# A change to a kernel

A Trainium2 kernel in raw Bass. Each change is traced through the code before it is run; then its result is given, and at the end why.

## The inputs

From the reference program:

~~~python
D_MODEL = 1024
BATCH = 1
SEQ = 512
DEPTH = 4
N_MIXERS = 3
EXPAND = 2
D_INNER = EXPAND * D_MODEL
CONF_KERNEL = 31
SHORT_KERNEL = 3
FOX_HEADS = 16
FOX_HEAD_DIM = D_INNER // FOX_HEADS
Q_BLOCK = 128
NORM_EPS = 1e-6
N_A = (DEPTH + 2) // 3
N_B = (DEPTH + 1) // 3
N_C = DEPTH // 3
DEPTH_2 = 1
HEAD_DIM = 64
N_HEADS_A = 8
N_IDX_HEADS = 8
IDX_DIM = 32
TOPK_TOKENS = 256
N_HEADS_B = 8
N_KV_GROUPS_B = 2
HEADS_PER_GROUP = N_HEADS_B // N_KV_GROUPS_B
CMP_BLOCK = 32
CMP_STRIDE = 16
CMP_HIDDEN = 128
SLC_BLOCK = 64
N_SLC_BLOCKS = 16
WINDOW = 512
FORCED_SCORE = 1.0e4
N_BUCKETS = 32
MAX_DISTANCE = 128
D_FF = 4 * D_MODEL
Q_BLOCK_A = 128
Q_BLOCK_B = 64
EPS = 1e-6
W_QA = N_HEADS_A * HEAD_DIM
W_KA = HEAD_DIM
W_VA = HEAD_DIM
W_QI = N_IDX_HEADS * IDX_DIM
W_KI = IDX_DIM
W_WI = N_IDX_HEADS
W_QB = N_HEADS_B * HEAD_DIM
W_KVB = 6 * N_KV_GROUPS_B * HEAD_DIM
W_GB = 3 * N_HEADS_B
W_GATE = 2 * D_MODEL
_drawn_inputs = setup_inputs
def setup_inputs(seed=0):
    out = dict(first_inputs(seed))
    for name, value in second_inputs(seed + 1).items():
        if name != "x":
            out[name + "_2"] = value
    return out
def setup_inputs(seed=0):
    import zlib
    import numpy as np
    out = dict(_drawn_inputs(seed))
    spreads = {}
    factors = {'a_conv_b': 3.935,
     'a_ln_b': 7.112,
     'b_q_norm': 3.692,
     'b_k_norm': 4.119,
     'norm_mix_2': 5.909,
     'cmp_pe_k_2': 8.0,
     'cmp_pe_v_2': 4.081,
     'norm_mlp_2': 3.504,
     'norm_final_2': 2.719}
    for name, (base, spread) in spreads.items():
        noise = np.random.default_rng([zlib.crc32(name.encode()), seed]).standard_normal(out[name].shape)
        drawn = base * np.exp(spread * noise) if base else spread * noise
        out[name] = __import__('jax').numpy.asarray(drawn.astype(out[name].dtype))
    for name, factor in factors.items():
        out[name] = (out[name] * factor).astype(out[name].dtype)
    return out
~~~

## The kernel

This version passes the check below. Parts that the changes do not touch are left out, as marked.

~~~python
from contextlib import ExitStack
import numpy as np
import concourse.bass as bass
from concourse import mybir
ALU = mybir.AluOpType
ACT = mybir.ActivationFunctionType
F32 = mybir.dt.float32
F32R = mybir.dt.float32r
P = 128
T = 512
NB = T // P
D = 1024
# ... lines 13 to 22 left out
OFF = [0, 128, 384, 768]
class Signal:
    def __init__(self, sem):
        self.sem, self.n, self.at = sem, 0, {}
# ... lines 27 to 29 left out
    def then_inc(self, signal, *key, by=1):
        if self.ins is not None:
            self.ins.then_inc(signal.sem, by)
            return
        assert key not in signal.at, key
        signal.n += by
        signal.at[key] = signal.n
class Engine:
    def __init__(self, e):
        self.e, self.seen = e, {}
    def wait_ge(self, signal, *key):
        if self.e is not None and self.seen.get(signal, 0) < signal.at[key]:
            self.seen[signal] = signal.at[key]
            self.e.wait_ge(signal.sem, signal.at[key])
    def mm(self, o, l, r, first, last):
        return Op(None if self.e is None else self.e.matmul(o, l, r, start=first, stop=last, skip_group_check=True))
    def turn(self, o, i, identity):
        return Op(None if self.e is None else self.e.transpose(o, i, identity))
    def act(self, o, i, f, **kw):
        return Op(None if self.e is None else self.e.activation(o, i, f, **kw))
    def tt(self, o, a, b, op):
        return Op(None if self.e is None else self.e.tensor_tensor(o, a, b, op))
    def ts(self, o, a, s1, s2, op0, op1=None):
        if op1 is None:
            return Op(None if self.e is None else self.e.tensor_scalar(o, a, s1, None, op0))
        return Op(None if self.e is None else self.e.tensor_scalar(o, a, s1, s2, op0, op1))
    def stt(self, o, a, s, b, op0, op1):
        return Op(None if self.e is None else self.e.scalar_tensor_tensor(o, a, s, b, op0, op1))
    def copy(self, o, i):
        return Op(None if self.e is None else self.e.tensor_copy(o, i))
# ... lines 60 to 62 left out
        return Op(None if self.e is None else self.e.affine_select(out=o, in_=o, compare_op=op, fill=fill, base=0, pattern=pattern,
                                                  channel_multiplier=step))
    def reciprocal(self, o, i):
        return Op(None if self.e is None else self.e.reciprocal(o, i))
# ... lines 67 to 76 left out
    def ttr(self, o, a, b, scale, start, op0, op1, acc):
        return Op(None if self.e is None else self.e.tensor_tensor_reduce(o, a, b, scale, start, op0, op1, acc))
    def dma(self, o, i):
        return Op(None if self.e is None else self.e.dma_start(o, i))
def build_program(nc, x, a_norm, a_w_in, a_conv_w, a_conv_b, a_ln_g, a_ln_b, a_w_out, b_norm,
# ... lines 82 to 85 left out
    with ctx:
# ... lines 87 to 94 left out
        WR = sb("WR", 2 * 2048)
# ... lines 96 to 99 left out
        identr = sb("identr", P, F32R)
        caus = sb("caus", P)
        MR = sb("MR", 1280, F32R)
        ident = sb("ident", P)
# ... lines 104 to 111 left out
        HT = sb("HT", 2 * T)
        SQ = sb("SQ", 2 * T)
        DG = sb("DG", 2 * T)
        AR = sb("AR", 21600)
        banks = [ctx.enter_context(nc.psum_tensor(f"ps{i}", [P, T], F32)) for i in range(8)]
        def t3(ap, a):
            return ap.rearrange("p (a b) -> p a b", a=a)
# ... lines 119 to 126 left out
        RB, RB2 = halfs(HT)
        SQS, DGS = halfs(SQ), halfs(DG)
        small_of, small_at = {}, [0]
        def small(n, *key):
            if key not in small_of:
                if small_at[0] + n > 512:
                    small_at[0] = 0
                small_of[key] = SM[:, small_at[0]:small_at[0] + n]
                small_at[0] += n
            return small_of[key]
# ... lines 137 to 146 left out
        for name, _, n in VA_ROWS:
            va[name] = VA[:, NVA:NVA + n]
            NVA += n
        for n, (name, _) in enumerate(VB_ROWS):
# ... lines 151 to 205 left out
        for i in range(8):
            cols(w2in, (2240 + 256 * i, 256), used=(s_g, "gate", 2 * i + 1))
# ... lines 208 to 215 left out
        def chunk_width(i):
            kind, _, what, _ = specs[i]
            if kind == "in":
                return sum(n for _, n in what)
            return sum(n for _, n in what[0]) if kind == "deep" else 512
# ... lines 221 to 231 left out
        w_landed = [sig("w_landed0"), sig("w_landed1")]
        w_hi, w_lo = sig("w_hi"), sig("w_lo")
        def load_chunk(sp, i):
            kind, w, what, _ = specs[i]
            slot = WR[:, (i % 2) * 2048:(i % 2 + 1) * 2048]
# ... lines 237 to 242 stand in the diff
                if kind == "deep":
                    src = src[:, what[1]:what[1] + 4, :]
                o = 0
                for n, (c0, width) in enumerate(runs):
                    sp.dma(dst[:, :, o:o + width], src[:, :, c0:c0 + width]).then_inc(
                        w_landed[i % 2], i, n - len(runs), by=16)
                    o += width
            elif kind == "out":
                sp.dma(slot.rearrange("p (k c) -> p k c", k=2), src[:, what:what + 2, :]).then_inc(
                    w_landed[i % 2], i, -1, by=16)
            else:
                sp.dma(slot.rearrange("p (k c) -> p k c", k=4), src[:, :, what:what + 512]).then_inc(
                    w_landed[i % 2], i, -1, by=16)
        def split_hi(act, i):
            if i < len(specs):
                for n, (r, h) in enumerate(zip(halves(WR, i), halves(WH, i))):
# ... lines 259 to 261 left out
                    act.act(h, r, ACT.Copy).then_inc(w_hi, i, n)
        def split_lo(pool, i):
            if i < len(specs):
                for n, (r, h, l) in enumerate(zip(halves(WR, i), halves(WH, i), halves(WL, i))):
                    pool.wait_ge(w_hi, i, n)
                    pool.tt(l, r, h, ALU.subtract).then_inc(w_lo, i, n)
# ... lines 268 to 270 left out
        def gemm(pe, i, half, o, gen):
            pe.wait_ge(w_lo, i, half)
# ... lines 273 to 279 left out
        def gemm_tokens(pe, i, part, tb, o, gen):
            sl = slice(tb * P, (tb + 1) * P)
            for n in range(2):
                pe.wait_ge(w_lo, i, n)
# ... lines 284 to 292 left out
        def rsqrt_vector(dve, name, src, n, scale):
            v, s, y, a, b, c, r = (small(n, name, i) for i in range(7))
            dve.ts(v, src, scale, EPS, ALU.mult, ALU.add).then_inc(rs_dve, name, "v")
            dve.wait_ge(rs_act, name)
            dve.reciprocal(y, s).then_inc(rs_dve, name, "y")
# ... lines 298 to 422 left out
        def project_tensor(pe, p, first):
            nk, c0 = TILES[p], first
            def add(k, n):
# ... lines 426 to 480 left out
        def setup_sync(sp):
# ... lines 482 to 491 left out
            for j in range(2):
                rows = a_conv_w[j].rearrange("k (t p) -> (k t) p", p=P)
# ... lines 494 to 803 left out
        def conv_scalar(act, j, at):
# ... lines 805 to 814 left out
            for i in at["start"]:
# ... lines 816 to 819 left out
                if POOL_TAPS[i] == PAD:
                    act.act(acc_of(i), U[i][:, PAD:], ACT.Identity, scale=conv_w(j, PAD, i),
                            bias=a_vec("conv_b", j, i)).then_inc(a_prod, j, i, "start")
# ... lines 823 to 1235 left out
        def layer_b_scalar(act):
# ... lines 1237 to 1257 left out
            for h in range(18):
# ... lines 1259 to 1275 left out
                if 1 <= h <= 16:
                    for i in range(NB):
                        act.wait_ge(b_ttr, h - 1, i)
                        act.act(BP[i], BP[i], ACT.Exp, scale=-1.0, bias=small(1, "b_max", h - 1, i),
                                accum_out=small(4, "b_sum", h - 1)[:, i:i + 1]).then_inc(b_exp, h - 1, i)
# ... lines 1281 to 1396 left out
        def layer_c_scalar(act):
            for i in range(KE):
# ... lines 1399 to 1406 left out
                act.act(CY[i], CU[i % 2][:, 2:], ACT.Copy, scale=va["c_conv"][:, 32 + i:33 + i]).then_inc(c_y, i)
# ... lines 1408 to 1426 left out
        s_row, s_tokv, s_gate, s_fix = sig("s_row"), sig("s_tokv"), sig("s_gate"), sig("s_fix")
        s_i, s_relu, s_acc, s_top, s_mask = (sig(n) for n in ("s_i", "s_relu", "s_acc", "s_top", "s_mask"))
        s_w1 = [sig("s_w1k"), sig("s_w1v")]
        s_w2, s_tab = sig("s_w2"), [sig("s_tab_b"), sig("s_tab_a0"), sig("s_tab_a1")]
        s_pe, s_pek, s_c, s_cst, s_gelu, s_ck = (sig(n) for n in ("s_pe", "s_pek", "s_c", "s_cst", "s_gelu", "s_ck"))
        s_cs, s_cp, s_cexp, s_ct, s_cev = (sig(n) for n in ("s_cs", "s_cp", "s_cexp", "s_ct", "s_cev"))
        u_s, u_ttr, u_exp, u_sh, u_t, u_ev = (sig(n) for n in ("u_s", "u_ttr", "u_exp", "u_sh", "u_t", "u_ev"))
        u_w, u_o, s_step = sig("u_w"), sig("u_o"), sig("s_step")
# ... lines 1435 to 1437 left out
        def take(n):
            taken[0] += n
            return ar(taken[0] - n, n)
        BIAS = take(8 * T)
        QA, QB = [take(T) for _ in range(4)], [take(T) for _ in range(4)]
        KA = take(T)
        KS, KW = [take(T) for _ in range(2)], [take(T) for _ in range(2)]
        VAA, VS, VW = take(NB * 64), take(NB * P), take(NB * P)
        S = take(1280)
        PC, PCT = take(NB * 256), take(2 * T)
        CK, CV = take(64), take(P)
        W2K, W2V = take(128), take(64)
# ... lines 1450 to 1457 stand in the diff
        RL = [take(T) for _ in range(2)]
        PES = [take(P) for _ in range(2)]
        W1 = [BIAS[:, i * 2048:(i + 1) * 2048] for i in range(2)]
        KC, VC = PC, PCT
        GT = [ar((16 + n) * T) for n in range(16)]
        MIX = [BIAS[:, n * T:(n + 1) * T] for n in range(8)]
        G3 = G.rearrange("p (b k) -> p k b", b=NB)
# ... lines 1465 to 1489 stand in the diff
                at, pp = IDX.index((i, h)), 32 * (h % 4)
                if at >= 2:
                    pe.wait_ge(s_relu, at - 2)
                else:
                    pe.wait_ge(s_tokv, 2 + at, 4)
                pe.wait_ge(s_row, "qi", h // 4)
                pe.wait_ge(s_row, "ki")
                pe.mm(banks[6 + h % 2][:, 0:n], QI[h // 4][pp:pp + 32, i * P:(i + 1) * P], KI[pp:pp + 32, 0:n],
# ... lines 1498 to 1506 left out
        def index_vector(dve, i, heads):
            n = (i + 1) * P
            acc = S[:, OFF[i]:OFF[i] + n]
            for h in heads:
                at, w = IDX.index((i, h)), WI[:, i * 8 + h:i * 8 + h + 1]
                dve.wait_ge(s_relu, at)
                if h == 0:
                    dve.wait_ge(s_tokv, i, 0)
                    dve.ts(acc, RL[at % 2][:, 0:n], w, None, ALU.mult).then_inc(s_acc, at)
                else:
                    dve.wait_ge(s_acc, at - 1)
                    dve.stt(acc, RL[at % 2][:, 0:n], w, acc, ALU.mult, ALU.add).then_inc(s_acc, at)
        def index_gpsimd(pool, i):
            pool.wait_ge(s_acc, IDX.index((i, 7)))
            a = S[:, OFF[i] + i * P:OFF[i] + (i + 1) * P]
            pool.select(a, ALU.is_ge, -3e38, [[-1, P]], 1).then_inc(s_fix, i)
# ... lines 1523 to 1525 left out
        BEST = best_steps(1, 2) + best_steps(3)
        def best_vector(dve, at, count, end):
            while count and at[0] < end:
                what, i, turn = BEST[at[0]]
                at[0] += 1
                count -= 1
                acc = S[:, OFF[i]:OFF[i] + (i + 1) * P]
                m = M8[:, 16 * i + 8 * (turn % 2):16 * i + 8 * (turn % 2) + 8]
                if what == "max":
                    if turn:
                        dve.wait_ge(s_top, "replace", i, turn - 1)
                    else:
                        dve.wait_ge(s_fix, i)
                    dve.max(m, acc).then_inc(s_top, what, i, turn)
                elif what == "replace":
                    dve.wait_ge(s_top, "max", i, turn)
                    dve.match_replace(acc, m, acc, -3.4e38).then_inc(s_top, what, i, turn)
                else:
                    dve.wait_ge(s_top, "replace", i, 15)
                    dve.ts(MR[:, OFF[i]:OFF[i] + (i + 1) * P], acc, -3.3e38, NEG, ALU.is_gt, ALU.mult).then_inc(
                        s_mask, i)
# ... lines 1547 to 1574 left out
        def compress_rest_scalar(act, n, *dst):
            for at, (g, o) in enumerate(dst):
# ... lines 1577 to 1579 left out
                act.act(o, banks[4][:, g * 31:g * 31 + 31], ACT.Gelu_apprx_tanh, bias=small(1, "cst", n)).then_inc(
                    s_gelu, n, at)
        def compressed_tensor(pe, i):
            pe.wait_ge(s_ck, 1)
            pe.wait_ge(s_row, "qb", 3)
            ncmp = 8 * i + 7
            for h in range(8):
# ... lines 1587 to 1589 left out
                elif h < 2 and i >= 2:
                    pe.wait_ge(s_cp, i - 2, h)
# ... lines 1592 to 1596 left out
        def compressed_vector(dve, i):
            ncmp, pc = 8 * i + 7, compressed_probs(i)
            c0 = 128 * i + 96
            bias = t3(BIAS, 8)[:, :, c0 - 16 * (ncmp - 1):c0 + 1:16][:, :, ::-1]
            mx, sm, rv = (small(8, "cmp", n, i) for n in range(3))
            dve.wait_ge(s_cs, i)
            dve.wait_ge(s_tab[0])
            dve.wait_ge(consts, "s_zero", 2)
            for half in range(2):
                bl = banks[4 + 2 * (i % 2) + half][:, 0:128].rearrange("p (h c) -> p h c", h=4)[:, :, 0:ncmp]
                dve.tt(pc[:, half::2, :], bl, bias[:, half::2, :], ALU.add).then_inc(s_cp, i, half)
            dve.wait_ge(s_cp, i, 1)
            dve.reduce(mx, pc, ALU.max).then_inc(s_cp, i, 2)
            dve.wait_ge(s_cp, i, 2)
            dve.ts(mx, mx, -1e29, None, ALU.max).then_inc(s_cp, i, 3)
            dve.wait_ge(s_cp, i, 3)
            dve.tt(pc, pc, mx.unsqueeze(2).broadcast_to([P, 8, ncmp]), ALU.subtract).then_inc(s_cp, i, 4)
            dve.wait_ge(s_cexp, i)
            dve.reduce(sm, pc, ALU.add).then_inc(s_cp, i, 5)
            dve.wait_ge(s_cp, i, 5)
            dve.ts(sm, sm, 1e-30, None, ALU.max).then_inc(s_cp, i, 6)
            dve.wait_ge(s_cp, i, 6)
            dve.reciprocal(rv, sm).then_inc(s_cp, i, 7)
            dve.wait_ge(s_cp, i, 7)
            dve.wait_ge(s_gate, "g")
            dve.tt(rv, rv, G[:, i * 24:i * 24 + 8], ALU.mult).then_inc(s_cp, i, 8)
            dve.wait_ge(s_cp, i, 8)
            dve.tt(pc, pc, rv.unsqueeze(2).broadcast_to([P, 8, ncmp]), ALU.mult).then_inc(s_cp, i, 9)
        def compressed_scalar(act, i):
            act.wait_ge(s_cp, i, 4)
            act.act(compressed_probs(i), compressed_probs(i), ACT.Exp).then_inc(s_cexp, i)
        def turned_tensor(pe, i):
            b = banks[(2, 3, 6, 7)[i]]
            pe.wait_ge(s_cp, i, 9)
            if i < 2:
                pe.wait_ge(s_row, "kk", i, 3)
            else:
                pe.wait_ge(s_cp, 3, i - 2)
            for g in range(2):
                op = pe.turn(b[:, g * P:(g + 1) * P], PC[:, i * 256 + g * P:i * 256 + (g + 1) * P], ident[:, :])
            op.then_inc(s_ct, i)
        def turned_scalar(act, i):
            act.wait_ge(s_ct, i)
# ... lines 1640 to 1725 stand in the diff
            for half in range(2):
                pe.wait_ge(x_new, 3, half)
                gemm(pe, CS0, half, banks[half][:, :], gen).then_inc(s_g, "qi", half)
            pe.wait_ge(x_new, 3, 4)
            rms_tensor(pe, 4, banks[4], SQUARES[4])
# ... lines 1731 to 1742 left out
            pe.wait_ge(s_row, "ka")
            gemm(pe, C_KV, 0, banks[2][:, :], gen).then_inc(s_g, "kv", 0)
            pe.wait_ge(s_row, "ki")
            gemm(pe, C_KV, 1, banks[3][:, :], gen).then_inc(s_g, "kv", 1)
            index_tensor(pe, 1, range(4))
            pe.wait_ge(s_row, "kv", 0, 3)
# ... lines 1749 to 1751 left out
            pe.wait_ge(s_row, "kv", 1, 3)
# ... lines 1753 to 1755 left out
            pe.wait_ge(s_row, "qi", 0)
# ... lines 1757 to 1759 left out
            pe.wait_ge(s_row, "qi", 1)
# ... lines 1761 to 1763 left out
            pe.wait_ge(s_row, "qb", 0)
# ... lines 1765 to 1768 left out
            pe.mm(banks[4][:, 0:64], W2K, HK, True, True).then_inc(s_c, "k")
            pe.wait_ge(s_cst, 1)
            for g in range(2):
                op = pe.mm(banks[5][:, g * 64:(g + 1) * 64], HV[:, g * 128:(g + 1) * 128], W2V, g == 0, True)
            op.then_inc(s_c, "v")
            index_tensor(pe, 3, range(4, 8))
            pe.wait_ge(s_row, "qb", 1)
            gemm(pe, C_QB + 1, 1, banks[1][:, :], gen).then_inc(s_g, "qb", 3)
            for j in range(2):
                for half in range(2):
                    pe.wait_ge(s_row, "qa" if j else "qb", half if j else 2 + half)
                    gemm(pe, C_QA + j, half, banks[half][:, :], gen).then_inc(s_g, "qa", 2 * j + half)
                    if half == 0:
                        if j:
                            turned_tensor(pe, 0)
# ... lines 1784 to 1820 stand in the diff
                    continue
                wh, wl = halves(WH, i)[half], halves(WL, i)[half]
                pe.wait_ge(w_lo, i, half)
                for k in range(8):
                    pe.mm(o, wh[:, k, :], hs(HH, k), k == 0, False)
                    pe.mm(o, wh[:, k, :], hs(HL, k), False, False)
                    pe.mm(o, wl[:, k, :], hs(HH, k), False, k == 7).then_inc(s_g, *(("step", k) if k < 7 else ("gate", n)))
            for quad in range(2):
                for br in range(2):
                    i = C_BR + 2 * quad + br
                    for n in range(4):
                        half, cc, b = n // 2, (n % 2) * P, banks[4 * br + n][:, :]
                        if quad:
                            pe.wait_ge(s_br_v, 0, br, n)
# ... lines 1835 to 1843 stand in the diff
                            pe.wait_ge(s_olv if s % 2 else s_olp, s)
                            wh, wl = halves(WH, i)[half][:, k, cc:cc + P], halves(WL, i)[half][:, k, cc:cc + P]
                            pe.mm(b, wh, hs(HH, s), k == 0, False)
                            pe.mm(b, wl, hs(HH, s), False, False)
                            op = pe.mm(b, wh, hs(HL, s), False, k == 3)
                        op.then_inc(s_br, quad, br, n)
            project_tensor(pe, 4, FIRST_F - 4)
        def rows_vector(dve, o, b, *key):
            dve.wait_ge(s_g, *GEMM_OF[key])
            dve.wait_ge(rb_made, 4)
            dve.tt(o, b[:, :], RB, ALU.mult).then_inc(s_row, *key)
        GEMM_OF = {("qi", 0): ("qi", 0), ("qi", 1): ("qi", 1), ("ka",): ("ka", 0), ("ki",): ("ka", 1)}
        def keys_vector(dve, half, o, b):
            for g in range(2):
                r = slice(64 * g, 64 * g + 64)
                dve.wait_ge(s_g, "kv", half)
                dve.tt(o[0:64, g * T:(g + 1) * T], b[r, :], RB[r, :], ALU.mult).then_inc(s_row, "kv", half, 2 * g)
                dve.tt(o[64:128, g * T:(g + 1) * T - 1], b[r, 1:T], RB[r, 1:T], ALU.mult).then_inc(
                    s_row, "kv", half, 2 * g + 1)
        def twice_vector(dve, half, o, b):
            for g in range(2):
                r = slice(64 * g, 64 * g + 64)
                for side in range(2):
                    dve.wait_ge(s_g, "kk", half)
                    dve.tt(o[g][64 * side:64 * side + 64, :], b[r, :], RB[r, :], ALU.mult).then_inc(
                        s_row, "kk", half, 2 * g + side)
        def queries_vector(dve, name, n, o):
            dve.wait_ge(s_g, name, n)
            dve.wait_ge(r_sum, 4)
            dve.stt(o, banks[n % 2][:, :], 0.125, RB, ALU.mult, ALU.mult).then_inc(s_row, name, n)
        def second_vector(dve):
# ... lines 1875 to 1880 left out
            for tb in range(NB):
                b, r = banks[4 + tb], RT[:, tb:tb + 1]
                dve.wait_ge(s_tok, 1, tb)
                dve.ts(WI[:, tb * 8:(tb + 1) * 8], b[:, 344:352], r, 8 ** -0.5 * 32 ** -0.5, ALU.mult, ALU.mult).then_inc(
                    s_tokv, tb, 0)
                dve.ts(VS[:, tb * P:(tb + 1) * P], b[:, 0:128], r, None, ALU.mult).then_inc(s_tokv, tb, 1)
                dve.ts(VW[:, tb * P:(tb + 1) * P], b[:, 128:256], r, None, ALU.mult).then_inc(s_tokv, tb, 2)
                dve.ts(G[:, tb * 24:(tb + 1) * 24], b[:, 256:280], r, None, ALU.mult).then_inc(s_tokv, tb, 3)
                dve.ts(VAA[:, tb * 64:(tb + 1) * 64], b[:, 280:344], r, None, ALU.mult).then_inc(s_tokv, tb, 4)
# ... lines 1890 to 1892 left out
            twice_vector(dve, 0, KS, banks[2])
            compress_vector(dve, 0)
            index_vector(dve, 1, range(4, 8))
            twice_vector(dve, 1, KW, banks[3])
            compress_rest_vector(dve, 0)
            index_vector(dve, 2, range(4))
            queries_vector(dve, "qb", 0, QB[0])
            compress_vector(dve, 1)
            index_vector(dve, 2, range(4, 8))
            queries_vector(dve, "qb", 1, QB[1])
            best_vector(dve, at, 6, 66)
            compress_rest_vector(dve, 1)
            index_vector(dve, 3, range(4))
            queries_vector(dve, "qb", 2, QB[2])
            best_vector(dve, at, 8, 66)
            dve.wait_ge(s_c, "k")
            dve.copy(CK, banks[4][:, 0:64]).then_inc(s_ck, 0)
            dve.wait_ge(s_c, "v")
            dve.copy(CV, banks[5][:, 0:128]).then_inc(s_ck, 1)
            index_vector(dve, 3, range(4, 8))
            queries_vector(dve, "qb", 3, QB[3])
            best_vector(dve, at, 8, 66)
            for j in range(2):
                for half in range(2):
                    queries_vector(dve, "qa", 2 * j + half, QA[2 * j + half])
                    best_vector(dve, at, (12, 12, 8, 0)[2 * j + half], len(BEST))
# ... lines 1919 to 1939 stand in the diff
                    for s in range(1, 8, 2):
# ... lines 1941 to 1947 stand in the diff
                    for n in range(4):
                        gt = GT[8 * br + 4 * quad + n]
                        dve.wait_ge(s_br, quad, br, n)
                        dve.wait_ge(s_gs, 8 * br + 4 * quad + n)
                        dve.tt(gt, banks[4 * br + n][:, :], gt, ALU.mult).then_inc(s_br_v, quad, br, n)
# ... lines 1953 to 1956 left out
        def second_scalar(act):
# ... lines 1958 to 1974 left out
            compress_rest_scalar(act, 1, *((g, HV[:, g * 128 + r * 32:g * 128 + r * 32 + 31])
# ... lines 1976 to 1979 left out
            for j in range(2):
                split_hi(act, C_QA + j + 1)
                if j:
                    turned_scalar(act, 0)
# ... lines 1984 to 2015 stand in the diff
            for n in range(4):
                split_hi(act, C_BR + n + 1)
            for k in range(KD):
                act.wait_ge(s_mix, k)
# ... lines 2020 to 2024 left out
        def table_gpsimd(pool, n, h0, first, count):
            src = bass.AP(scratch.tensor, (h0 + first) * NDIST, [[1, P], [NDIST, count], [1, T]])
            pool.wait_ge(bias_out)
            pool.dma(t3(BIAS, 8)[:, first:first + count, :], src).then_inc(s_tab[n], by=16)
        def second_gpsimd(pool):
# ... lines 2030 to 2034 left out
            for n, (w, pe_) in enumerate(((w1_k, pe_k), (w1_v, pe_v))):
                pool.dma(t3(W1[n], 16), w[0].rearrange("(l p) n -> p l n", p=P)).then_inc(s_w1[n], 0, by=16)
# ... lines 2037 to 2041 left out
            pool.memset(HV, 0.0).then_inc(consts, "s_zero", 1)
# ... lines 2043 to 2049 left out
            pool.wait_ge(s_c, 1, "rest")
            table_gpsimd(pool, 0, 8, 0, 8)
            pool.memset(PC, 0.0).then_inc(consts, "s_zero", 2)
            split_lo(pool, C_QB + 2)
            index_gpsimd(pool, 3)
# ... lines 2055 to 2061 stand in the diff
                split_lo(pool, C_GATE + n + 1)
            for s in range(0, 8, 2):
                pool.wait_ge(s_ohi, s)
                pool.tt(hs(HL, s), (QA + QB)[s], hs(HH, s), ALU.subtract).then_inc(s_olp, s)
            for n in range(4):
                split_lo(pool, C_BR + n + 1)
                if n % 2:
                    for m in range(4):
# ... lines 2070 to 2072 left out
                        pool.tt(MIX[k], GT[k], GT[8 + k], ALU.add).then_inc(s_mix, k)
# ... lines 2074 to 2095 left out
        def feed_forward_vector(dve):
            rms_vector(dve, 5, banks[6], 1)
            for n in range(32):
                dve.wait_ge(f_relu, n)
                dve.wait_ge(rb2_made, 5)
                dve.tt(FH[n], FR[n % 2], RB2, ALU.mult).then_inc(f_v, n, 0)
# ... lines 2102 to 2167 left out
        def sync_program(e):
            sp = Engine(e)
# ... lines 2170 to 2223 left out
        def _(eng):
            sync_program(eng)
        @block.tensor
        def _(eng):
            tensor_program(eng)
        @block.vector
        def _(eng):
            vector_program(eng)
        @block.scalar
        def _(eng):
            scalar_program(eng)
        @block.gpsimd
        def _(eng):
# ... lines 2237 to 2241 left out
def kernel(**inputs):
# ... lines 2243 to 2246 left out
    for name in _INS:
        a = np.ascontiguousarray(inputs[name])
        arrays[f"in_{name}"] = a
        args.append(nc.dram_tensor(f"in_{name}", a.shape, mybir.dt.from_np(a.dtype), kind="ExternalInput").ap())
    onehot = np.zeros((33, NDIST), np.float32)
    ends = BUCKET_AT[1:] + [NDIST]
    for n, (first, end) in enumerate(zip(BUCKET_AT, ends)):
# ... lines 2254 to 2256 left out
    args.append(nc.dram_tensor("in_onehot", onehot.shape, mybir.dt.float32, kind="ExternalInput").ap())
    args.append(nc.dram_tensor("out_y", (1, T, D), mybir.dt.float32, kind="ExternalOutput").ap())
# ... lines 2259 to 2261 left out
~~~

## The check

Each version is built for the chip and then run in the instruction-level simulator with its race detector on. The run must end, and the outputs must be finite and agree with the reference within bounds. A version can fail by a data race, a semaphore race, a deadlock, NaN or inf, wrong values, a read of memory that it has not written, or a refusal by the build. The simulator fills memory that was never written with NaN and refuses most reads of bytes that still belong to an earlier tile.

## Change 1, to the kernel above

~~~diff
--- before.py
+++ after.py
@@ -237,6 +237,8 @@
             src = w.rearrange("(k p) n -> p k n", p=P)
             if i >= 2:
                 sp.wait_ge(w_lo, i - 2, len(halves(WR, i - 2)) - 1)
+            if i == C_GATE + 2:
+                sp.wait_ge(u_t, 11, 0, 1)
             if kind in ("in", "deep"):
                 dst = slot.rearrange("p (k c) -> p k c", k=8 if kind == "in" else 4)
                 runs = what if kind == "in" else what[0]
@@ -1450,8 +1452,8 @@
         WI, G = take(NB * 8), take(NB * 24)
         HK, HV, PEK, M8 = take(64), take(256), take(64), take(64)
         over = taken[0]
-        SPT = take(1280)
-        SP = [take((i % 4 + 1) * P) for i in range(12)]
+        SPT = [take(1280) for _ in range(2)]
+        SETS = [[[take((i + 1) * P) for i in range(NB)] for _ in range(2)]]
         taken[0] = over
         QI = [take(T) for _ in range(2)]
         KI = take(T)
@@ -1465,25 +1467,35 @@
         CS0 = FIRST_S
         C_KV, C_KK, C_QB, C_QA, C_GATE, C_BR = CS0 + 4, CS0 + 5, CS0 + 6, CS0 + 8, CS0 + 10, CS0 + 18
         IDX = [(1, h) for h in range(8)] + [(2, h) for h in range(8)] + [(3, h) for h in range(8)]
-        class Unit:
+        def scattered(tile, second):
+            return [tile[:, 896:1024], second, tile[:, 512:896], tile[:, 0:512]]
+        SETS.append([scattered(SQ, RB2[:, 0:256]), scattered(DG, RB2[:, 256:512])])
+        W_FREE = WR[:, (C_GATE % 2) * 2048:(C_GATE % 2) * 2048 + 1280]
+        SETS.append([scattered(PC, HV), [W_FREE[:, OFF[i]:OFF[i] + (i + 1) * P] for i in range(NB)]])
+        T_OFF = [256, 0, 384, 768]
+        class Pair:
             def __init__(self, n):
-                self.n, self.h = n, n // 2 if n < 16 else n - 16
-                self.branch = n % 2 if n < 16 else 2
-                g, self.row = self.h // 4, 64 * (self.h % 2)
-                rows = slice(self.row, self.row + 64)
-                q = (QB if n < 16 else QA)[self.h // 2]
-                self.q = self.out = q[rows, :]
-                self.k = KA[rows, :] if n >= 16 else (KS, KW)[self.branch][g][rows, :]
-                self.gate = G3[:, 8 * (self.branch + 1) + self.h, :] if n < 16 else None
-                self.bias, self.bank = BIAS[:, self.h * T:(self.h + 1) * T], banks[self.h % 2]
+                self.n = n
+                self.pair, self.branch = (n // 2, n % 2) if n < 8 else (n - 8, 2)
+                self.g = self.pair // 2
+                self.q = self.out = (QB if n < 8 else QA)[self.pair]
+                self.k = KA if n >= 8 else (KS, KW)[self.branch][self.g]
+                h = 8 * (self.branch + 1) + 2 * self.pair
+                self.gate = G3[:, h:h + 2, :] if n < 8 else None
+                self.bias = [BIAS[:, (2 * self.pair + e) * T:(2 * self.pair + e + 1) * T] for e in range(2)]
+                self.bank = banks[self.pair % 2]
                 self.first, self.last = self.branch != 1, self.branch != 0
-                self.p = [SP[4 * (n % 3) + i] for i in range(NB)]
+                self.p = SETS[n % 3]
             def v(self, k):
                 if self.branch == 2:
                     return VAA[:, k * 64:(k + 1) * 64]
-                g = self.h // 4
-                return (VS, VW)[self.branch][:, k * P + g * 64:k * P + (g + 1) * 64]
-        UNITS = [Unit(n) for n in range(24)]
+                return (VS, VW)[self.branch][:, k * P + self.g * 64:k * P + (self.g + 1) * 64]
+            def scores(self, i, e):
+                b = ((4, 5), (2, 3))[(self.n + (i == 2)) % 2][e]
+                c = 256 if i == 0 else 0
+                return banks[b][:, c:c + (i + 1) * P]
+        PAIRS = [Pair(n) for n in range(12)]
+        BLOCKS = ((3, 0), (3, 1), (2, 0), (2, 1), (1, 0), (0, 0), (1, 1), (0, 1))
         def index_tensor(pe, i, heads):
             n = (i + 1) * P
             for h in heads:
@@ -1640,86 +1652,105 @@
             act.wait_ge(s_c, 1, "rest")
             act.act(PCT.rearrange("p (g t) -> p g t", g=2)[:, :, i * P:(i + 1) * P],
                     banks[(2, 3, 6, 7)[i]][:, 0:256].rearrange("p (g t) -> p g t", g=2), ACT.Copy).then_inc(s_cev, i)
-        def unit_scores_tensor(pe, u, i):
-            n, b = (i + 1) * P, banks[(4, 5, 2, 3)[i]]
-            if u.n:
-                pe.wait_ge(u_ttr, u.n - 1, i)
-            elif i < 2:
-                pe.wait_ge(s_cp, 2, i)
-            else:
-                pe.wait_ge(s_cev, i - 2)
-            if u.n < 16:
+        def rows_of(e):
+            return slice(64 * e, 64 * e + 64)
+        def pair_scores_tensor(pe, u, i):
+            n = (i + 1) * P
+            for e in range(2):
+                if i == 1:
+                    pe.wait_ge(u_ttr, u.n, 3, e)
+                elif u.n and i:
+                    pe.wait_ge(u_ttr, u.n - 1, 2 if i == 3 else 0, e)
+                elif i:
+                    pe.wait_ge(*((s_cp, 2, e) if i == 3 else (s_cev, e)))
+            if u.n < 8:
                 pe.wait_ge(s_row, "qb", 3)
                 pe.wait_ge(s_row, "kk", 1, 3)
             else:
                 pe.wait_ge(s_row, "qa", 3)
                 pe.wait_ge(s_row, "ka")
-            op = pe.mm(b[:, 0:n], u.q[:, i * P:(i + 1) * P], u.k[:, 0:n], True, u.n < 16 or i == 0)
-            if u.n >= 16 and i:
+            masked = u.n >= 8 and i
+            for e in range(2):
+                op = pe.mm(u.scores(i, e), u.q[rows_of(e), i * P:(i + 1) * P], u.k[rows_of(e), 0:n], True, not masked)
+                if not masked:
+                    op.then_inc(u_s, u.n, i, e)
+            if masked:
                 pe.wait_ge(s_mask, i)
-                op = pe.mm(b[:, 0:n], identr[:, :], MR[:, OFF[i]:OFF[i] + n], False, True)
-            op.then_inc(u_s, u.n, i)
-        def unit_scores_vector(dve, u, i):
+                for e in range(2):
+                    pe.mm(u.scores(i, e), identr[:, :], MR[:, OFF[i]:OFF[i] + n], False, True).then_inc(u_s, u.n, i, e)
+        def pair_scores_vector(dve, u, i, e):
             n = (i + 1) * P
-            dve.wait_ge(u_s, u.n, i)
-            dve.wait_ge(s_tab[0 if u.n < 16 else 1 if u.n < 20 else 2])
+            dve.wait_ge(u_s, u.n, 0 if i == 1 else i, e)
+            dve.wait_ge(s_tab[0 if u.n < 8 else 1 if u.n < 10 else 2])
             dve.wait_ge(s_acc, len(IDX) - 1)
             if u.n >= 3:
-                dve.wait_ge(u_t, u.n - 3, i)
-            dve.ttr(u.p[i], banks[(4, 5, 2, 3)[i]][:, 0:n], u.bias[:, 0:n][:, ::-1], -1.0, 3e38, ALU.add, ALU.min,
-                    small(1, "u_max", u.n, i)).then_inc(u_ttr, u.n, i)
-        def unit_scores_scalar(act, u, i):
-            act.wait_ge(u_ttr, u.n, i)
-            act.act(u.p[i], u.p[i], ACT.Exp, scale=-1.0, bias=small(1, "u_max", u.n, i),
-                    accum_out=small(4, "u_sum", u.n)[:, i:i + 1]).then_inc(u_exp, u.n, i)
-        def unit_shares_vector(dve, u):
-            for i in range(NB):
-                dve.wait_ge(u_exp, u.n, i)
-            r = small(4, "u_r", u.n)
-            dve.reciprocal(r, small(4, "u_sum", u.n)).then_inc(u_sh, u.n, "r")
+                dve.wait_ge(u_t, u.n - 3, i, e)
+            elif u.n == 2:
+                dve.wait_ge(s_ct, 3)
+                dve.wait_ge(s_c, "v")
+                dve.wait_ge(w_lo, C_GATE, 1)
+            dve.ttr(u.p[e][i], u.scores(i, e), u.bias[e][:, 0:n][:, ::-1], -1.0, 3e38, ALU.add, ALU.min,
+                    small(1, "u_max", u.n, i, e)).then_inc(u_ttr, u.n, i, e)
+        def pair_scores_scalar(act, u, i, e):
+            act.wait_ge(u_ttr, u.n, i, e)
+            act.act(u.p[e][i], u.p[e][i], ACT.Exp, scale=-1.0, bias=small(1, "u_max", u.n, i, e),
+                    accum_out=small(8, "u_sum", u.n)[:, 4 * e + i:4 * e + i + 1]).then_inc(u_exp, u.n, i, e)
+        def pair_shares_vector(dve, u):
+            for i, e in BLOCKS:
+                dve.wait_ge(u_exp, u.n, i, e)
+            r = small(8, "u_r", u.n)
+            dve.reciprocal(r, small(8, "u_sum", u.n)).then_inc(u_sh, u.n, "r")
             dve.wait_ge(u_sh, u.n, "r")
             if u.gate is not None:
                 dve.wait_ge(s_gate, "g")
-                dve.tt(r, r, u.gate, ALU.mult).then_inc(u_sh, u.n, "g")
+                dve.tt(t3(r, 2), t3(r, 2), u.gate, ALU.mult).then_inc(u_sh, u.n, "g")
                 dve.wait_ge(u_sh, u.n, "g")
-            for i in range(NB):
-                dve.ts(u.p[i], u.p[i], r[:, i:i + 1], None, ALU.mult).then_inc(u_sh, u.n, i)
-        def unit_turn_tensor(pe, u, i):
-            pe.wait_ge(u_sh, u.n, i)
-            if i >= 2:
-                pe.wait_ge(u_ev, u.n, i - 2)
-            elif u.n:
-                pe.wait_ge(u_ev, u.n - 1, i + 2)
-            else:
-                pe.wait_ge(s_cev, i + 2)
-            for k in range(i + 1):
-                op = pe.turn(banks[6 + i % 2][:, k * P:(k + 1) * P], u.p[i][:, k * P:(k + 1) * P], ident[:, :])
-            op.then_inc(u_t, u.n, i)
-        def unit_turn_scalar(act, u, i):
-            n = (i + 1) * P
-            act.wait_ge(u_t, u.n, i)
+            for i, e in BLOCKS:
+                dve.ts(u.p[e][i], u.p[e][i], r[:, 4 * e + i:4 * e + i + 1], None, ALU.mult).then_inc(u_sh, u.n, i, e)
+        def pair_turn_tensor(pe, u, i):
+            for e in range(2):
+                if i < 3:
+                    pe.wait_ge(u_ev, u.n, i + 1, e)
+                elif u.n:
+                    pe.wait_ge(u_ev, u.n - 1, 1, e)
+                else:
+                    pe.wait_ge(s_cev, e + 2)
+                for m in (1, 0) if i == 1 else (i,):
+                    pe.wait_ge(u_sh, u.n, m, e)
+                    for k in range(m + 1):
+                        c = (256 if m == 0 else 0) + k * P
+                        op = pe.turn(banks[6 + e][:, c:c + P], u.p[e][m][:, k * P:(k + 1) * P], ident[:, :])
+                    op.then_inc(u_t, u.n, m, e)
+        def pair_turn_scalar(act, u, i, e):
+            n = 384 if i == 1 else (i + 1) * P
+            act.wait_ge(u_t, u.n, i if i > 1 else 0, e)
             if u.n:
-                act.wait_ge(u_w, u.n - 1, 3)
-            act.act(SPT[:, OFF[i]:OFF[i] + n], banks[6 + i % 2][:, 0:n], ACT.Copy).then_inc(u_ev, u.n, i)
-        def unit_weigh_tensor(pe, u, i):
-            o = u.bank[u.row:u.row + 64, i * P:(i + 1) * P]
-            if i == 0 and u.first:
+                act.wait_ge(u_w, u.n - 1, i)
+            act.act(SPT[e][:, T_OFF[i]:T_OFF[i] + n], banks[6 + e][:, 0:n], ACT.Copy).then_inc(u_ev, u.n, i, e)
+        def pair_weigh_tensor(pe, u, i):
+            if i == 3 and u.first:
                 if u.n < 4:
-                    pe.wait_ge(s_row, "qa", 2 + u.n // 2)
+                    pe.wait_ge(s_row, "qa", 2 + u.pair)
                 else:
-                    pe.wait_ge(u_o, u.n - 3 if u.n < 16 else 2 * u.n - 19 if u.n < 18 else u.n - 2)
-            pe.wait_ge(u_ev, u.n, i)
-            if u.branch == 0:
-                r, g = 32 * (u.h % 4), u.h // 4
-                pe.wait_ge(s_ck, 1)
-                for n in range(NB):
-                    pe.wait_ge(s_cev, n)
-                pe.mm(o, CV[r:r + 32, g * 64:(g + 1) * 64], PCT[r:r + 32, g * T + i * P:g * T + (i + 1) * P], i == 0, False)
+                    pe.wait_ge(u_o, u.n - 3 if u.n < 9 else 7 if u.n == 9 else u.n - 2)
+            for e in range(2):
+                pe.wait_ge(u_ev, u.n, i, e)
             for tb in range(NB):
                 pe.wait_ge(s_tokv, tb, 4)
-            for k in range(i + 1):
-                op = pe.mm(o, u.v(k), SPT[:, OFF[i] + k * P:OFF[i] + (k + 1) * P],
-                           u.branch == 2 and i == 0 and k == 0, k == i)
+            for m in (1, 0) if i == 1 else (i,):
+                o = [u.bank[rows_of(e), m * P:(m + 1) * P] for e in range(2)]
+                if u.branch == 0:
+                    pe.wait_ge(s_ck, 1)
+                    for n in range(NB):
+                        pe.wait_ge(s_cev, n)
+                    for e in range(2):
+                        r = 32 * ((2 * u.pair + e) % 4)
+                        pe.mm(o[e], CV[r:r + 32, u.g * 64:(u.g + 1) * 64],
+                              PCT[r:r + 32, u.g * T + m * P:u.g * T + (m + 1) * P], m == 3, False)
+                for k in range(m + 1):
+                    for e in range(2):
+                        op = pe.mm(o[e], u.v(k), SPT[e][:, T_OFF[m] + k * P:T_OFF[m] + (k + 1) * P],
+                                   u.branch == 2 and m == 3 and k == 0, k == m)
             op.then_inc(u_w, u.n, i)
         def second_tensor(pe):
             gen = 4
@@ -1784,37 +1815,33 @@
                             turned_tensor(pe, 1)
                         compressed_tensor(pe, 2 * j)
                         compressed_tensor(pe, 2 * j + 1)
-            for n in range(26):
-                u, w = UNITS[n] if n < 24 else None, UNITS[n - 2] if n >= 2 else None
+            for n in range(14):
+                u, w = PAIRS[n] if n < 12 else None, PAIRS[n - 2] if n >= 2 else None
                 if n == 1:
                     turned_tensor(pe, 2)
                     turned_tensor(pe, 3)
                 if w:
-                    unit_turn_tensor(pe, w, 0)
-                    unit_turn_tensor(pe, w, 1)
+                    pair_turn_tensor(pe, w, 3)
                 if u:
-                    unit_scores_tensor(pe, u, 3)
+                    pair_scores_tensor(pe, u, 3)
+                    pair_scores_tensor(pe, u, 2)
                 if w:
-                    unit_weigh_tensor(pe, w, 0)
-                    unit_turn_tensor(pe, w, 2)
-                    unit_weigh_tensor(pe, w, 1)
+                    pair_weigh_tensor(pe, w, 3)
+                    pair_turn_tensor(pe, w, 2)
                 if u:
-                    unit_scores_tensor(pe, u, 2)
+                    pair_scores_tensor(pe, u, 1)
+                    pair_scores_tensor(pe, u, 0)
                 if w:
-                    unit_turn_tensor(pe, w, 3)
-                if u:
-                    unit_scores_tensor(pe, u, 1)
-                    unit_scores_tensor(pe, u, 0)
-                if w:
-                    unit_weigh_tensor(pe, w, 2)
-                    unit_weigh_tensor(pe, w, 3)
+                    pair_weigh_tensor(pe, w, 2)
+                    pair_turn_tensor(pe, w, 1)
+                    pair_weigh_tensor(pe, w, 1)
             for n in range(16):
                 if n >= 4:
                     pe.wait_ge(s_gq, n - 4)
                 elif n < 2:
-                    pe.wait_ge(u_o, 22 + n)
+                    pe.wait_ge(u_o, 10 + n)
                 else:
-                    pe.wait_ge(u_ttr, 23, n)
+                    pe.wait_ge(u_ttr, 11, 0, n - 2)
                 i, half, o = C_GATE + n // 2, n % 2, banks[n % 4][:, :]
                 if n < 15:
                     gemm(pe, i, half, o, gen).then_inc(s_g, "gate", n)
@@ -1835,9 +1862,9 @@
                         elif br == 0:
                             pe.wait_ge(s_gq, 12 + n)
                         elif n < 2:
-                            pe.wait_ge(u_ttr, 23, n)
+                            pe.wait_ge(u_ttr, 11, 2, n)
                         else:
-                            pe.wait_ge(u_ev, 23, n)
+                            pe.wait_ge(u_ev, 11, 1, n - 2)
                         pe.wait_ge(w_lo, i, half)
                         for k in range(4):
                             s = br * 4 + k
@@ -1919,21 +1946,24 @@
                     if half == 0:
                         compressed_vector(dve, 2 * j)
                         compressed_vector(dve, 2 * j + 1)
-            for n in range(26):
-                if n == 16:
+            for n in range(14):
+                if n == 8:
                     best_vector(dve, at, len(BEST), len(BEST))
-                if 1 <= n <= 24:
-                    unit_shares_vector(dve, UNITS[n - 1])
-                if n < 24:
-                    small(4, "u_sum", n)
-                    for i in (3, 2, 1, 0):
-                        unit_scores_vector(dve, UNITS[n], i)
-                        if i < 2:
-                            best_vector(dve, at, 2, len(BEST))
-                if n >= 2 and UNITS[n - 2].last:
-                    u = UNITS[n - 2]
-                    dve.wait_ge(u_w, u.n, 3)
-                    dve.copy(u.out, u.bank[u.row:u.row + 64, :]).then_inc(u_o, u.n)
+                if n < 12:
+                    small(8, "u_sum", n)
+                    for i, e in BLOCKS[:4]:
+                        pair_scores_vector(dve, PAIRS[n], i, e)
+                    best_vector(dve, at, 4, len(BEST))
+                if 1 <= n <= 12:
+                    pair_shares_vector(dve, PAIRS[n - 1])
+                if n < 12:
+                    for i, e in BLOCKS[4:]:
+                        pair_scores_vector(dve, PAIRS[n], i, e)
+                    best_vector(dve, at, 4, len(BEST))
+                if n >= 2 and PAIRS[n - 2].last:
+                    u = PAIRS[n - 2]
+                    dve.wait_ge(u_w, u.n, 1)
+                    dve.copy(u.out, u.bank[:, :]).then_inc(u_o, u.n)
             for n in range(16):
                 dve.wait_ge(s_g, "gate", n)
                 if n == 15:
@@ -1941,7 +1971,7 @@
                         dve.wait_ge(s_ohi, s)
                         dve.tt(hs(HL, s), (QA + QB)[s], hs(HH, s), ALU.subtract).then_inc(s_olv, s)
                 else:
-                    dve.wait_ge(u_w, 23, 3)
+                    dve.wait_ge(u_w, 11, 1)
                 dve.tt(GT[n], banks[n % 4][:, :], RB, ALU.mult).then_inc(s_gq, n)
             for quad in range(2):
                 for br in range(2):
@@ -1984,32 +2014,26 @@
                     turned_scalar(act, 1)
                 compressed_scalar(act, 2 * j)
                 compressed_scalar(act, 2 * j + 1)
-            for n in range(26):
-                u, w = UNITS[n] if n < 24 else None, UNITS[n - 2] if n >= 2 else None
+            for n in range(14):
+                u, w = PAIRS[n] if n < 12 else None, PAIRS[n - 2] if n >= 2 else None
                 if n == 1:
                     turned_scalar(act, 2)
                     turned_scalar(act, 3)
-                if w:
-                    unit_turn_scalar(act, w, 0)
-                    unit_turn_scalar(act, w, 1)
-                if u:
-                    unit_scores_scalar(act, u, 3)
-                if w:
-                    unit_turn_scalar(act, w, 2)
-                if u:
-                    unit_scores_scalar(act, u, 2)
-                if w:
-                    unit_turn_scalar(act, w, 3)
-                if u:
-                    unit_scores_scalar(act, u, 1)
-                    unit_scores_scalar(act, u, 0)
+                for i in (3, 2, 1):
+                    if w:
+                        for e in range(2):
+                            pair_turn_scalar(act, w, i, e)
+                    if u:
+                        for m, e in BLOCKS:
+                            if m == i or m == 0 and i == 1:
+                                pair_scores_scalar(act, u, m, e)
             for n in range(16):
                 if n % 2 == 0:
                     split_hi(act, C_GATE + n // 2 + 1)
                 if n == 15:
                     for s in range(8):
                         act.wait_ge(s_g, *(("step", s) if s < 7 else ("gate", 15)))
-                        act.wait_ge(u_o, 16 + 2 * s + 1 if s < 4 else 4 * (s - 4) + 3)
+                        act.wait_ge(u_o, 8 + s if s < 4 else 2 * (s - 4) + 1)
                         act.act(hs(HH, s), (QA + QB)[s], ACT.Copy).then_inc(s_ohi, s)
                 act.wait_ge(s_gq, n)
                 act.act(GT[n], GT[n], ACT.Sigmoid).then_inc(s_gs, n)
@@ -2055,7 +2079,7 @@
             split_lo(pool, C_QA + 1)
             split_lo(pool, C_QA + 2)
             for n in range(2):
-                pool.wait_ge(u_ttr, 7 + 8 * n, 0)
+                pool.wait_ge(u_ttr, 3 + 4 * n, 0, 1)
                 pool.wait_ge(s_cp, 3, 1)
                 table_gpsimd(pool, 1 + n, 0, 4 * n, 4)
             for n in range(8):
~~~

### Trace

1. The hunks, in order.
 - `load_chunk`: the load of chunk `C_GATE + 2` gains a wait on `u_t, 11, 0, 1`.
 - Arena: `SPT` becomes two tiles of 1280 and one probability set of 2 × 1280 stays in `AR`.
 - `Pair` replaces `Unit`: two more sets in `SQ`/`DG`/`RB2` and `PC`/`HV`/`W_FREE`; 12 pairs; score banks 2 to 5; `BLOCKS`, `T_OFF`.
 - Score, share and turn functions take `(n, i, e)` keys; weigh waits on such keys and signals `u_w` by `(n, i)`.
 - The PE loop, gate waits, branch waits, DVE loop, ACT loop and pool table waits are re-keyed.

2. Arena. Before: 1280 + 3 × 1280 = 5120 columns from `over`. After: 2 × 1280 + 2 × 1280 = 5120. The extent is unchanged. `SPT[1]` now lies at 1280..2560 past `over`; if only the printed `QI`, `KI`, `RL` takes precede, it covers part of `QI[1]`, `KI` and `RL`. Does ACT overwrite `RL` while DVE still reads it? ACT's first copy waits `u_t`, which follows `u_sh`, which follows `u_ttr`, whose instruction waited `s_acc, len(IDX) - 1`. The index matmuls on `KI` precede the turns on PE, and the Trainium skill's TensorE page says matmuls complete in program order. Ordered.

3. Set 1 is `SQ[896:1024]`, `RB2[0:256]`, `SQ[512:896]`, `SQ[0:512]` for e=0, and likewise `DG` with `RB2[256:512]`. Widths are 128, 256, 384, 512 and the parts are disjoint. The printed later user of `RB2` is the feed-forward, with `rb2_made, 5`, after the whole stage. Norm 4's squares were consumed before `r_sum, 4`, on which the query rows wait. The remaining old readers are in omitted lines; nothing printed contradicts the reuse.

4. Set 2 is `PC` with `HV` (e=0) and 1280 columns of the `C_GATE % 2` slot of `WR` (e=1). First writer is pair 2, which waits `s_ct, 3` (all turns of `PC`), `s_c, "v"` (the matmuls on `HV`) and `w_lo, C_GATE, 1`. `split_lo` reads `WR` after `w_hi`, so both engines' reads of the chunk are finished. The next load into the slot is `C_GATE + 2`; does it land under pair 11? The turn order of pair 11 is i=3, i=2, then for each e m=1, m=0; the last increment is `u_t, 11, 0, 1`, the one awaited. Does that wait form a cycle? Chunk `C_GATE` is split before the loop (`C_QA + 2`), and ACT and pool split `C_GATE + 2` only in the gate loop. No pair instruction needs it. Later sync work in omitted lines is not visible.

5. Score banks. Pair 0: i=3,1,0 use banks 4,5; i=2 uses 2,3. Pair 1: i=3,1,0 use 2,3; i=2 uses 4,5. Pair 0, i=3 waits `s_cp, 2, e`, the reads of compressed block 2 in banks 4,5; i=2 waits `s_cev, e`, the copies out of banks 2,3. Pair 1, i=3 waits `u_ttr, 0, 2, e`, the right bank; i=2 waits `u_ttr, 0, 0, e`, after `(1, e)` in `BLOCKS`. In every pair i=1 waits `u_ttr, n, 3, e`. Block 0 has no wait of its own: can PE write columns 256:384 while DVE reads block 1 in that bank? DVE's wait for i=1 names `u_s, n, 0, e`, so it begins after both writes. Closed. Block 0's `start` clears the bank's bits, but block 1, mask included, has finished by then and does not accumulate again.

6. Row tiles. e=0 and e=1 scores use rows 0-63 and 64-127 and write different banks. The `CV` matmuls at rows r and r+32 write one bank, but partitions 0-63 and 64-127, hence different quadrants; the skill's PSUM page places the measured collision on one bank × quadrant. Safe by that measure.

7. Accumulation in banks 0/1. Branch 0, m=3: `CV` starts for each e, clearing bits of its own quadrants across the bank; m=2,1,0 begin without start and overwrite. Branch 1 adds. Branch 2 starts at m=3, k=0 for each e. Bank reuse: pair 0 waits `qa` 2, pair 2 `qa` 3, pair 4 `u_o, 1`, 6 `u_o, 3`, 8 `u_o, 5`, 9 `u_o, 7`, 10 `u_o, 8`, 11 `u_o, 9`. Each is the previous drain of the same bank, and each key exists because `last` holds there.

8. Turns. Bank `6 + e`: pair 0 i=3 waits `s_cev, 2 + e`; i=2 waits `u_ev, n, 3, e`; i=1 waits `u_ev, n, 2, e` and writes m=1 at 0:256 and m=0 at 256:384; the next pair waits `u_ev, n-1, 1, e`. ACT copies 384 columns after `u_t, n, 0, e`, to `SPT[e][0:384]`, matching `T_OFF` 0 and 256; i=2 lands at 384, i=3 at 768..1280. The overwrite waits `u_w, n-1, i`, incremented after that piece's last matmul.

9. Loop order, middle trip n=5 (u=5, w=3). PE turn(3,3) needs shares of 3, done by DVE in trip 4; scores(5,3) and (5,2) need trip 4's ttrs; weigh(3,3) needs ACT's first copy; turn(3,2) needs the same; scores(5,1) needs ttr(5,3) at DVE's start; weigh and turn follow ACT's copies. DVE's share of 4 needs ACT's trip-4 exponentials. ACT alternates copy 3, exp 3, copy 2, exp 2, copy 1, exp 1/0, matching. Is a cycle possible at n=2, where DVE waits `s_ct, 3`? PE issues those turns in trip 1. By n=8 DVE has finished the mask (the loop allows up to 64 steps earlier, the same as before), before scores that need `s_mask`. Trips 12 and 13 drain pairs 10 and 11. No cycle.

10. Values. `gate` slices two heads of 4 blocks, matching `t3(r, 2)` with index 4e+i. The keys `KS` and `KW` are duplicated in both halves by `twice_vector`. `small` use is 24 columns per pair, 288 in all, below one wrap of 512 and equal to the old total. Table reloads wait `u_ttr, 3, 0, 1` and `u_ttr, 7, 0, 1`, the last bias reads of heads 0-3 and 4-7; pairs 8,9 wait table 1 and 10,11 table 2.

11. After the loop. Banks 0,1 wait `u_o, 10` and `11`; banks 2,3 `u_ttr, 11, 0, e` (pair 11 is odd, so its 3,1,0 are there); 4,5 `u_ttr, 11, 2, e`; 6,7 `u_ev, 11, 1, e`. `GT` overlays keys and values and its writes wait `u_w, 11, 1`. `u_o, 8 + s` and `2 * (s - 4) + 1` name the pairs that drain `QA[s]` and `QB[s - 4]`.

12. Nothing found fails. The riskiest new access is pair 11's use of the weight slot, closed by `sp.wait_ge(u_t, 11, 0, 1)` on one side and `w_lo, C_GATE, 1` on the other. The remaining doubt is hidden users of `SQ`, `DG` and `RB2`. The forecast is a pass.

Verdict before the run: it passes the check (chance of passing: 85 in 100).

### Result

The version passed the check. It also gave the right result on a Trainium2 chip.

## Why change 1 passed

A near version failed with a data race:

~~~text
PsumBankConflict: PSUM bank conflict (core 0): DVE READ(ps4) and the earlier PE WRITE(ps4) both use PSUM bank 4, partitions 0-31, and nothing orders them: the earlier instruction is PE instruction #8354 and engine DVE is only synchronized with PE instructions through #8352.
Prior Instruction I-10058 :  PE Matmult out=[dt.float32@ps4_set+256:[[512, 128], [1, 128]]] in=[dt.float32@AR_set+8704:[[21600, 64], [1, 128]], dt.float32@AR_set+6144:[[21600, 64], [1, 128]]] start_tensor_calc=True stop_tensor_calc=True tile_size=(64, 128) tile_position=(0, 0)  update:S[u_s]++1
[cut]
~~~

From that version to this one:

~~~diff
--- before.py
+++ after.py
@@ -1681,5 +1681,5 @@
         def pair_scores_vector(dve, u, i, e):
             n = (i + 1) * P
-            dve.wait_ge(u_s, u.n, i, e)
+            dve.wait_ge(u_s, u.n, 0 if i == 1 else i, e)
             dve.wait_ge(s_tab[0 if u.n < 8 else 1 if u.n < 10 else 2])
             dve.wait_ge(s_acc, len(IDX) - 1)
~~~

The easiest place to break is the PSUM bank that blocks 1 and 0 of a pair now share: `c = 256 if i == 0 else 0` puts block 0 at columns 256:384 of block 1's bank, and block 0's scores carry no `u_ttr` wait. PE issues blocks 1 and 0 back to back, so DVE must not read block 1 until block 0 is also written. `dve.wait_ge(u_s, u.n, 0 if i == 1 else i, e)` does that.

The near version waited on `u_s, u.n, i, e`. Its message shows PE #8354 writing `ps4_set+256`, block 0 of e=0, from the `KS[0]` and `QB[0]` regions of `AR_set`, so pair 0. DVE was ordered only through #8352. That is two instructions earlier, which fits block 1 of e=0, with block 1 of e=1 between them. Likely the DVE read is block 1's `ttr`; the message gives only its bank and partitions.

The deciding rule is in the Trainium skill's PSUM page: two engines on one bank and quadrant collide even at disjoint columns, and the hardware does not arbitrate. The message enforces the same rule. The other direction is closed by `pe.wait_ge(u_ttr, u.n, 3, e)` and the next pair's waits on `u_ttr`.

The trace in hindsight. The forecast was right. Step 5 decided it: it asked whether PE could write 256:384 while DVE reads block 1, and closed that with the wait the near version lacks.

Step 2 is false where it says `SPT[1]` "covers part of `QI[1]`, `KI` and `RL`". Past `over`, `QI[1]` is 512..1024 and `KI` 1024..1536, so `SPT[1]` at 1280..2560 meets only `KI` and `RL`; `QI[1]` lies under `SPT[0]`. The ordering argument still holds.

Steps 3 and 4 rested partly on left-out lines: older users of `SQ`, `DG` and `RB2`, and later sync work. The pass settles these for the checker. Step 6's row-tile doubt gave no fault in the run, and the chip result was right.

To carry over. When two score blocks are packed into disjoint columns of one PSUM bank, check that the reader of the first waits for the writer of the last, or that this writer waits for the reader, because the conflict goes by bank and quadrant and not by column.
